# A change to a kernel

A Trainium2 kernel in Tile. Each change is traced through the code before it is run; then its result is given, and at the end why.

## The inputs

From the reference program:

~~~python
D_MODEL = 1024
BATCH = 1
SEQ = 1024
DEPTH = 4
N_MIXERS = 3
EPS = 1e-6
N_GLA = (DEPTH + 2) // 3
N_SGU = (DEPTH + 1) // 3
N_FOX = DEPTH // 3
GLA_HEADS = 4
GLA_DK = D_MODEL // (2 * GLA_HEADS)
GLA_DV = D_MODEL // GLA_HEADS
GLA_KD = GLA_HEADS * GLA_DK
GLA_VD = GLA_HEADS * GLA_DV
GLA_RANK = 16
GLA_NORMALIZER = 16.0
GLA_CHUNK = 64
GLA_IN = 2 * GLA_KD + 2 * GLA_VD + GLA_RANK
SGU_WIDTH = D_MODEL
SGU_GROUPS = 4
SGU_GDIM = SGU_WIDTH // SGU_GROUPS
SGU_CHUNK = 128
SGU_IN = 3 * SGU_WIDTH
FOX_HEADS = 16
FOX_DH = 64
FOX_AD = FOX_HEADS * FOX_DH
FOX_BLOCK = 128
FOX_IN = 4 * FOX_AD + FOX_HEADS
FORGET_BIAS_INIT = 2.0
kernel_name = "hybrid_gla_sgu_fox_trunk"
_drawn_inputs = setup_inputs
def setup_inputs(seed: int = 0) -> dict:
    key = jax.random.key(seed)
    ks = jax.random.split(key, 32)
    D = D_MODEL
    nrm = lambda k, shape, s: jax.random.normal(k, shape, jnp.float32) * s
    return {
        "x": nrm(ks[0], (BATCH, SEQ, D), 1.0),
        "c": nrm(ks[1], (BATCH, D), 1.0),
        "norm_pre_g": 1.0 + nrm(ks[2], (DEPTH, D), 0.1),
        "norm_post_g": 1.0 + nrm(ks[3], (DEPTH, D), 0.1),
        "w_mod": nrm(ks[4], (DEPTH, D, 3 * D), D ** -0.5),
        "b_mod": nrm(ks[5], (DEPTH, 3 * D), 0.01),
        "gla_w_in": nrm(ks[6], (N_GLA, D, GLA_IN), D ** -0.5),
        "gla_w_a2": nrm(ks[7], (N_GLA, GLA_RANK, GLA_KD), GLA_RANK ** -0.5),
        "gla_b_a": nrm(ks[8], (N_GLA, GLA_KD), 0.1),
        "gla_g_head": 1.0 + nrm(ks[9], (N_GLA, GLA_HEADS, GLA_DV), 0.1),
        "gla_w_out": nrm(ks[10], (N_GLA, GLA_VD, D), GLA_VD ** -0.5),
        "sgu_w_in": nrm(ks[11], (N_SGU, D, SGU_IN), D ** -0.5),
        "sgu_ln_g": 1.0 + nrm(ks[12], (N_SGU, SGU_WIDTH), 0.1),
        "sgu_ln_b": nrm(ks[13], (N_SGU, SGU_WIDTH), 0.1),
        "sgu_w_s": nrm(ks[14], (N_SGU, SGU_GROUPS, SGU_CHUNK, SGU_CHUNK), SGU_CHUNK ** -0.5),
        "sgu_b_s": 1.0 + nrm(ks[15], (N_SGU, SGU_GROUPS, SGU_CHUNK), 0.1),
        "sgu_w_out": nrm(ks[16], (N_SGU, SGU_WIDTH, D), SGU_WIDTH ** -0.5),
        "fox_w_in": nrm(ks[17], (N_FOX, D, FOX_IN), D ** -0.5),
        "fox_b_f": FORGET_BIAS_INIT + nrm(ks[18], (N_FOX, FOX_HEADS), 0.1),
        "fox_g_q": 1.0 + nrm(ks[19], (N_FOX, FOX_DH), 0.1),
        "fox_g_k": 1.0 + nrm(ks[20], (N_FOX, FOX_DH), 0.1),
        "fox_w_out": nrm(ks[21], (N_FOX, FOX_AD, D), FOX_AD ** -0.5),
    }
def setup_inputs(seed=0):
    import zlib
    import numpy as np
    out = dict(_drawn_inputs(seed))
    spreads = {}
    factors = {'fox_b_f': 25.896, 'fox_g_q': 2.889, 'fox_g_k': 2.991}
    for name, (base, spread) in spreads.items():
        noise = np.random.default_rng([zlib.crc32(name.encode()), seed]).standard_normal(out[name].shape)
        drawn = base * np.exp(spread * noise) if base else spread * noise
        out[name] = __import__('jax').numpy.asarray(drawn.astype(out[name].dtype))
    for name, factor in factors.items():
        out[name] = (out[name] * factor).astype(out[name].dtype)
    return out
~~~

## The kernel

This version passes the check below. Parts that the changes do not touch are left out, as marked.

~~~python
from contextlib import ExitStack
import concourse.bass as bass
import concourse.tile as tile
from concourse import mybir
from concourse.masks import make_identity
from concourse._compat import with_exitstack
F32 = mybir.dt.float32
F32R = mybir.dt.float32r
U8 = mybir.dt.uint8
AF = mybir.ActivationFunctionType
ALU = mybir.AluOpType
AX = mybir.AxisListType
P = 128
SEQ = 1024
D = 1024
NT = SEQ // P
KT = D // P
EPS = 1e-6
BIG = 1.0e30
GLA_H, GLA_DK, GLA_DV = 4, 128, 256
LEVELS = (64, 32, 16, 8, 4, 2, 1)
FOX_H, FOX_DH = 16, 64
class Trunk:
    def __init__(self, ctx, tc, a, out, layers):
        self.tc, self.nc, self.a, self.out, self.layers = tc, tc.nc, a, out, layers
        PS = bass.MemoryType.PSUM
        pool = lambda name, bufs, **kw: ctx.enter_context(tc.tile_pool(name=name, bufs=bufs, **kw))
        self.cp = pool("const", 1)
        self.hp = pool("hp", 1)
        self.wp = pool("wp", 8)
        self.sp = pool("sp", 31)
        self.tp = pool("tp", 2)
        self.mp = pool("mp", 4)
        self.pj = pool("pj", 3, space=PS)
        self.pm = pool("pm", 3, space=PS)
        self.pb = pool("pb", 2, space=PS)
        self.dp = pool("dp", 1, space=bass.MemoryType.DRAM)
        self.n = 0
        self.bg = []
        self.wseq, self.wdone, self.wnext = [], [], 0
        self.filler, self.pace, self.due = [], 1, 0
        self.last = {}
    def nm(self, s):
        self.n += 1
        return f"{s}_{self.n}"
    def s2(self, shape, dt=F32):
        return self.sp.tile([P] + shape, dt, tag="s2", name=self.nm("s2"))
    def s2f(self, shape, dt=F32):
        return self.sp.tile([P] + shape, dt, tag="s2", name=self.nm("s2"))
    def small(self, shape, dt=F32, tag="sm", bufs=None):
        return self.mp.tile([P] + shape, dt, tag=tag, name=self.nm(tag), bufs=bufs)
    def ps(self, tag="pj"):
        p = {"pj": self.pj, "pm": self.pm, "pb": self.pb}[tag]
        return p.tile([P, 512], F32, tag=tag, name=self.nm(tag))
    def setup(self):
        nc, cp, a = self.nc, self.cp, self.a
        self.ident = cp.tile([P, P], F32, name="ident")
        make_identity(nc, self.ident)
        self.ones = cp.tile([P, P], F32, name="ones")
        nc.vector.memset(self.ones, 1.0)
        self.zero = cp.tile([P, 4], F32, name="zero")
        nc.vector.memset(self.zero, 0.0)
        self.half = cp.tile([P, 8], F32, name="neghalf")
        nc.vector.memset(self.half, -0.5)
        self.junk = cp.tile([P, 256], mybir.dt.bfloat16, name="junk")
        L = a["norm_pre_g"].shape[0]
        rows = cp.tile([P, P], F32, name="rows")
# ... lines 68 to 70 left out
        def put(key, ap, cnt):
            nonlocal n
            nc.sync.dma_start(out=rows[n:n + cnt, 0:ap.shape[1]], in_=ap)
            self.vcol[key] = n
            n += cnt
# ... lines 76 to 89 left out
        self.vec = cp.tile([P, P], F32, name="vec")
        nc.vector.tensor_copy(self.vec, pt[:, 0:P])
        c0 = self.vcol["c"]
        th = cp.tile([P, KT], F32, name="cth")
        nc.scalar.activation(th, self.vec[:, c0:c0 + KT], AF.Tanh, scale=0.5)
        nc.vector.scalar_tensor_tensor(th, th, 1.0, self.vec[:, c0:c0 + KT], op0=ALU.add, op1=ALU.mult)
        self.cond = cp.tile([P, KT], F32, name="cond")
        nc.vector.tensor_scalar(self.cond, th, 0.5, None, op0=ALU.mult)
        g0 = self.vcol["ghead"]
        self.ghalf = cp.tile([P, 16], F32, name="ghalf")
        nc.vector.tensor_scalar(self.ghalf, self.vec[:, g0:g0 + 16], 0.5, None, op0=ALU.mult)
        self.hTh = self.hp.tile([P, KT, SEQ], F32R, name="hTh")
        self.hTl = self.hp.tile([P, KT, SEQ], F32R, name="hTl")
        self.xd = [self.dp.tile([SEQ, D], F32, name=f"xd{i}") for i in range(max(1, len(self.layers) - 1))]
        self.yd = [self.dp.tile([SEQ, D], F32, name=f"yd{i}") for i in range(len(self.layers))]
# ... lines 105 to 107 left out
    def masks(self):
        nc, cp = self.nc, self.cp
        self.lmask = cp.tile([P, len(LEVELS), P], U8, name="lmask")
        self.upper = cp.tile([P, P], F32, name="upper")
        nc.gpsimd.affine_select(out=self.upper, in_=self.ones, pattern=[[1, P]], compare_op=ALU.is_ge, fill=0.0, base=-1,
                                channel_multiplier=-1)
        same = [self.ones]
        for s in LEVELS:
            m = self.s2([P])
            v = m.rearrange("p (b s) -> p b s", s=s)
            nc.gpsimd.affine_select(out=v, in_=self.ones.rearrange("p (b s) -> p b s", s=s), pattern=[[-s, P // s], [0, s]],
                                    compare_op=ALU.is_ge, fill=0.0, base=0, channel_multiplier=1)
            nc.gpsimd.affine_select(out=v, in_=v, pattern=[[s, P // s], [0, s]], compare_op=ALU.is_ge, fill=0.0,
                                    base=s - 1, channel_multiplier=-1)
            same.append(m)
        for li in range(len(LEVELS)):
            nc.vector.tensor_tensor(self.lmask[:, li, :], same[li], same[li + 1], op=ALU.subtract)
        self.cmix = cp.tile([P, 2, P], F32, name="cmix")
        nc.gpsimd.memset(self.cmix, 0.0)
    def mod_pieces(self, l, cols, wide=False):
        nc, a = self.nc, self.a
        if cols[0] < 4 and self.G[l] is None:
            self.G[l] = self.cp.tile([P, KT], F32, name=f"G{l}")
            self.SH[l] = self.cp.tile([P, KT], F32, name=f"SH{l}")
        elif cols[0] >= 4:
            self.gg[l] = self.cp.tile([P, D], F32, tag="gg", name=f"gg{l}", bufs=1)
        G, SH, gg = self.G[l], self.SH[l], self.gg[l]
        pieces = []
        def col(j):
            st = {}
            def begin():
                acc = self.sp.tile([P, 512], F32, tag="md", name=self.nm("md"), bufs=3)
                nc.gpsimd.memset(acc, 0.0)
                nc.sync.dma_start(out=acc[0:1, :], in_=a["b_mod"][l:l + 1, j * 512:(j + 1) * 512])
                st["acc"] = acc
                if wide:
                    st["pt"] = self.ps("pb")
                    nc.tensor.matmul(st["pt"][:, 0:4], self.ident, self.zero, start=True, stop=False)
            def step(kp):
                w = []
                if wide:
                    wt = self.wp.tile([P, 2, 512], F32, tag="whl", name=self.nm("md2"))
                    self.last["sp"] = nc.sync.dma_start(out=wt, in_=a["w_mod"][l, 2 * kp * P:(2 * kp + 2) * P, j * 512:(j + 1) * 512]
                                      .rearrange("(i p) n -> p i n", p=P))
                    w = [wt[:, i, :] for i in range(2)]
                else:
                    for i in range(2):
                        w.append(self.sp.tile([P, 512], F32, tag="md", name=self.nm("md"), bufs=3))
                for i in range(2):
                    kt = 2 * kp + i
                    if wide and kp % 2 and i:
                        for c in range(4):
                            nc.tensor.matmul(st["pt"][:, c:c + 1], w[i][:, c * P:(c + 1) * P], self.cond[:, kt:kt + 1],
                                             start=False, stop=False)
                        continue
                    if not wide:
                        nc.sync.dma_start(out=w[i], in_=a["w_mod"][l, kt * P:(kt + 1) * P, j * 512:(j + 1) * 512])
                    ins = nc.vector.scalar_tensor_tensor(st["acc"], w[i], self.cond[:, kt:kt + 1], st["acc"],
                                                         op0=ALU.mult, op1=ALU.add)
                    if not wide:
                        self.tc.keep_in_program_order(ins)
            def finish():
                acc = st["acc"]
                if j < 4:
                    pt = st["pt"] if wide else self.ps("pm")
                    for i in range(4):
                        nc.tensor.matmul(pt[:, i:i + 1], acc[:, i * P:(i + 1) * P], self.ones[:, 0:1],
                                         start=not wide, stop=not wide or i == 3)
                    k0 = (j % 2) * 4
                    if j < 2:
                        nc.vector.tensor_copy(SH[:, k0:k0 + 4], pt[:, 0:4])
                    else:
                        g0 = self.vcol["gpre"] + l * KT + k0
                        nc.vector.scalar_tensor_tensor(G[:, k0:k0 + 4], pt[:, 0:4], 1.0, self.vec[:, g0:g0 + 4],
                                                       op0=ALU.add, op1=ALU.mult)
                else:
                    cs = (j - 4) * 512
                    gp = self.s2([512])
                    nc.sync.dma_start(out=gp, in_=a["norm_post_g"][l:l + 1, cs:cs + 512].partition_broadcast(P))
                    pt = self.ps("pm")
                    nc.tensor.matmul(pt, self.ones, acc, start=True, stop=True)
                    nc.vector.tensor_tensor(gg[:, cs:cs + 512], pt, gp, op=ALU.mult)
            pieces.append(lambda: (begin(), step(0)))
            for kp in range(1, 4):
                pieces.append((lambda kp: lambda: step(kp))(kp))
            pieces.append(finish)
        for j in cols:
            col(j)
        return pieces
    def background(self, n):
        for _ in range(min(n, len(self.bg))):
            self.bg.pop(0)()
    def load_w(self, srcs):
        nc = self.nc
        ncol = sum(s.shape[1] for s in srcs)
        parts = []
        for p4 in range(2):
            raw = self.wp.tile([P, 4, ncol], F32, tag="wraw", name=self.nm("wraw"), bufs=2)
# ... lines 206 to 211 left out
            hi = self.wp.tile([P, 4, ncol], F32R, tag="whl", name=self.nm("whi"))
            lo = self.wp.tile([P, 4, ncol], F32R, tag="whl", name=self.nm("wlo"))
            nc.scalar.copy(hi, raw)
            nc.gpsimd.tensor_tensor(lo, raw, hi.bitcast(F32), op=ALU.subtract)
            parts.append((hi, lo))
        return lambda kt: (parts[kt // 4][0][:, kt % 4, :], parts[kt // 4][1][:, kt % 4, :])
    def plan(self, srcs):
        self.wseq.append(srcs)
    def getw(self, ahead=1):
        while len(self.wdone) < min(self.wnext + 1 + ahead, len(self.wseq)):
            self.wdone.append(self.load_w(self.wseq[len(self.wdone)]))
        w = self.wdone[self.wnext]
        self.wnext += 1
        return w
    def mm3(self, ps, lh, ll, rh, rl, first, last):
        nc = self.nc
        nc.tensor.matmul(ps, lh, rh, start=first, stop=False)
        nc.tensor.matmul(ps, lh, rl, start=False, stop=False)
        nc.tensor.matmul(ps, ll, rh, start=False, stop=last)
    def proj_tok(self, w, t, ncol, c0=0):
        ps = self.ps("pj")
        ts = slice(t * P, (t + 1) * P)
        for kt in range(KT):
            wh, wl = w(kt)
            self.mm3(ps[:, 0:ncol], self.hTh[:, kt, ts], self.hTl[:, kt, ts],
                     wh[:, c0:c0 + ncol], wl[:, c0:c0 + ncol], kt == 0, kt == KT - 1)
        return ps
    def tick(self):
        self.due += self.pace
        while self.due >= 1:
            self.due -= 1
            self.step()
    def step(self):
        while self.filler and next(self.filler[0], self) is self:
            self.filler.pop(0)
    def drain(self):
        while self.filler:
            self.step()
        self.due = 0
    def fill(self, gen, pace=1):
        self.filler.append(gen)
        self.pace = pace
    def proj_feat(self, w, c0, hf, between=None):
        ps = self.ps("pj")
        ts = slice(hf * 512, (hf + 1) * 512)
        for kt in range(KT):
            wh, wl = w(kt)
            self.mm3(ps, wh[:, c0:c0 + P], wl[:, c0:c0 + P], self.hTh[:, kt, ts], self.hTl[:, kt, ts],
                     kt == 0, kt == KT - 1)
            if between is not None and kt == 3:
                between()
        return ps
    def rsq(self, ss, n, scale, bias=EPS):
        nc = self.nc
        r = self.small([n], tag=f"r{n}")
        nc.gpsimd.tensor_scalar(r, ss, scale, bias, op0=ALU.mult, op1=ALU.add)
        nc.gpsimd.tensor_tensor(r, r, self.half[:, 0:1].to_broadcast([P, n]) if n > 8 else self.half[:, 0:n], op=ALU.pow)
        return r
    def entry_n(self, xt, inplace=False):
        nc = self.nc
        ss = self.small([1], tag="ss1")
        if inplace:
            xn = xt
            nc.scalar.activation(self.s2([D], mybir.dt.bfloat16), xt, AF.Square, accum_out=ss)
        else:
            xn = self.tp.tile([P, D], F32, tag="x", name=self.nm("xn"), bufs=4)
            nc.scalar.activation(xn, xt, AF.Square, accum_out=ss)
        r = self.rsq(ss, 1, 1.0 / D)
        nc.vector.tensor_scalar(xn, xt, r, None, op0=ALU.mult)
        return xn
    def entry_a(self, xn):
        nc = self.nc
        pts = []
        for k4 in range(2):
            pt = self.ps("pm")
            for i in range(4):
                kt = k4 * 4 + i
                nc.tensor.transpose(pt[:, i * P:(i + 1) * P], xn[:, kt * P:(kt + 1) * P], self.ident)
            pts.append(pt)
        return pts
    def entry_b(self, l, t, k4, src, h32):
        nc = self.nc
        G, SH = self.G[l], self.SH[l]
# ... lines 295 to 307 left out
    def entry(self, l, t, xn):
        for k4, pt in enumerate(self.entry_a(xn)):
            self.entry_b(l, t, k4, pt, self.s2([4, P]))
    def plan_out(self, w_out):
        for _ in range(2):
            for cb in range(4):
                self.plan([w_out[:, cb * 256:(cb + 1) * 256]])
    def out_proj(self, li, l, x_src):
        nc = self.nc
        nxt = self.layers[li + 1] if li + 1 < len(self.layers) else None
        for hf in range(2):
            o = [[self.s2([512]) for _ in range(2)] for _ in range(4)]
            ss = [self.small([4], tag="so4", bufs=8) for _ in range(4)]
            for cb in range(4):
                w = self.getw()
                for t in range(4):
                    ps = self.proj_tok(w, hf * 4 + t, 256)
                    with self.tc.high_priority():
                        nc.vector.tensor_tensor(o[t][cb // 2][:, (cb % 2) * 256:(cb % 2) * 256 + 256], ps[:, 0:256],
                                                self.gg[l][:, cb * 256:(cb + 1) * 256], op=ALU.mult)
                        nc.scalar.activation(self.junk, ps[:, 0:256], AF.Square, accum_out=ss[t][:, cb:cb + 1])
                    self.tick()
                self.background(1)
            self.drain()
            self.background(len(self.bg))
            self.fill(self.post(li, nxt, hf, o, ss, x_src))
        if nxt is None:
            self.drain()
    def post(self, li, nxt, hf, o, ss, x_src):
        nc = self.nc
        dst = self.out if nxt is None else self.xd[li]
        def load(t):
            xt = self.tp.tile([P, D], F32, tag="x", name=self.nm("x"), bufs=4)
            nc.sync.dma_start(out=xt, in_=x_src[(hf * 4 + t) * P:(hf * 4 + t + 1) * P, :])
            return xt
        def head(t, xt):
            tt = hf * 4 + t
            s1 = self.small([1], tag="ss1")
            nc.vector.reduce_sum(s1, ss[t], axis=AX.X)
            r = self.rsq(s1, 1, 1.0 / D)
            for c in range(2):
                cs = slice(c * 512, (c + 1) * 512)
                nc.vector.scalar_tensor_tensor(xt[:, cs], o[t][c], r, xt[:, cs], op0=ALU.mult, op1=ALU.add)
            nc.sync.dma_start(out=dst[tt * P:(tt + 1) * P, :], in_=xt)
            return None if nxt is None else self.entry_n(xt)
        def tail(t, xn):
            if nxt is not None:
                self.entry(nxt, hf * 4 + t, xn)
# ... lines 356 to 368 left out
    def split_feat(self, li, hf, kept, kts=range(KT)):
        nc = self.nc
        ts = slice(hf * 512, (hf + 1) * 512)
        for kt in kts:
            if kt in kept:
                y = kept[kt][hf]
            else:
                y = self.s2([512])
                nc.sync.dma_start(out=y, in_=self.yd[li][kt * P:(kt + 1) * P, ts])
            nc.scalar.copy(self.hTh[:, kt, ts], y)
            e = nc.vector if kt % 2 else nc.gpsimd
            e.tensor_tensor(self.hTl[:, kt, ts], y, self.hTh[:, kt, ts].bitcast(F32), op=ALU.subtract)
            yield
    def split_tok(self, li, t, kept, yscale):
        nc = self.nc
        ts = slice(t * P, (t + 1) * P)
        ya, yb = self.s2([512]), self.s2([256])
        nc.sync.dma_start(out=ya, in_=self.yd[li][ts, 0:512])
        nc.sync.dma_start(out=yb, in_=self.yd[li][ts, 512:768])
        for k4 in range(2):
            pt = self.ps("pm")
            for i in range(4):
                kt = k4 * 4 + i
                if kt < 4:
                    src = ya[:, kt * P:(kt + 1) * P]
                elif kt < 6:
                    src = yb[:, (kt - 4) * P:(kt - 3) * P]
                else:
                    src = kept[:, t % 2, (kt - 6) * P:(kt - 5) * P]
                nc.tensor.transpose(pt[:, i * P:(i + 1) * P], src, self.ident)
            ks = slice(k4 * 4, k4 * 4 + 4)
            y32 = self.s2([4, P])
            nc.vector.tensor_tensor(y32, pt.rearrange("p (k t) -> p k t", t=P),
                                    yscale[:, ks].unsqueeze(2).to_broadcast([P, 4, P]), op=ALU.mult)
            nc.scalar.copy(self.hTh[:, ks, ts], y32)
            nc.gpsimd.tensor_tensor(self.hTl[:, ks, ts], y32, self.hTh[:, ks, ts].bitcast(F32), op=ALU.subtract)
    def gla(self, li, l, x_src):
        nc, a = self.nc, self.a
        j = l // 3
        w_in, w_out = a["gla_w_in"][j], a["gla_w_out"][j]
        QO, KO, VO, ZO, AO = 0, 512, 1024, 2048, 3072
        R = 16
        q, k, v, b, o, r = {}, {}, {}, {}, {}, {}
        def plan_v(h):
            self.plan([w_in[:, VO + h * 256:VO + (h + 1) * 256]] + ([w_in[:, AO:AO + R]] if h == 0 else []))
        def plan_qk(h):
            self.plan([w_in[:, QO + h * P:QO + (h + 1) * P], w_in[:, KO + h * P:KO + (h + 1) * P]])
        def plan_z(h):
            self.plan([w_in[:, ZO + h * 256:ZO + (h + 1) * 256]])
        def do_v(h, w, hf):
            ncol = 256 + R if h == 0 else 256
            if h == 0:
                al = self.small([4, R], tag="al")
            for t in range(hf * 4, hf * 4 + 4):
                ps = self.proj_tok(w, t, ncol)
                if t % 2 == 0:
                    v[h, t // 2] = self.s2([2, 256])
                with self.tc.high_priority():
                    nc.scalar.copy(v[h, t // 2][:, t % 2, :], ps[:, 0:256])
                if h == 0:
                    nc.vector.tensor_copy(al[:, t % 4, :], ps[:, 256:256 + R])
                self.tick()
            if h == 0:
                pt = self.ps("pm")
                for t in range(4):
                    nc.tensor.transpose(pt[0:R, t * P:(t + 1) * P], al[:, t, :], self.ident)
                nc.scalar.copy(alT[hf][0:R], pt[0:R, :])
                nc.vector.tensor_tensor(alT[hf][32:32 + R], pt[0:R, :], alT[hf][0:R].bitcast(F32), op=ALU.subtract)
                nc.scalar.copy(alT[hf][64:64 + R], pt[0:R, :])
        def do_qk(h, w, hf):
            qk = self.tp.tile([P, 2, 512], F32, tag="x", name=self.nm("qk"), bufs=4)
            q[h, hf], k[h, hf] = qk[:, 0, :], qk[:, 1, :]
            ps = self.proj_feat(w, 0, hf, self.tick)
            with self.tc.high_priority():
                nc.scalar.activation(q[h, hf], ps, AF.Copy, scale=GLA_DK ** -0.5)
            self.tick()
            ps = self.proj_feat(w, P, hf, self.tick)
            with self.tc.high_priority():
                nc.vector.tensor_copy(k[h, hf], ps)
            self.tick()
        def decay(hs, hf):
            lg = []
            for h in hs:
                ba = self.vec[:, self.vcol["ba"] + j * 4 + h:self.vcol["ba"] + j * 4 + h + 1]
                ps = self.ps("pm")
                nc.tensor.matmul(ps, wa[0:96, h * P:(h + 1) * P], alT[hf][0:96], start=True, stop=True)
                t1, mn = self.s2([512]), self.s2([512])
                nc.scalar.activation(t1, ps, AF.Abs, bias=ba)
                nc.vector.tensor_scalar(mn, ps, ba, 0.0, op0=ALU.add, op1=ALU.min)
                lg.append((t1, mn))
            yield
            for t1, mn in lg:
                nc.scalar.activation(t1, t1, AF.Exp, scale=-1.0)
            yield
            for t1, mn in lg:
                self.tc.keep_in_program_order(nc.scalar.activation(t1, t1, AF.Ln, bias=1.0))
            yield
            for h, (t1, mn) in zip(hs, lg):
                nc.vector.tensor_tensor(mn, mn, t1, op=ALU.subtract)
                b[h, hf] = t1
                for c in range(4):
                    cs = slice(c * P, (c + 1) * P)
                    nc.vector.tensor_tensor_scan(t1[:, cs], self.ones, mn[:, cs], 0.0, op0=ALU.mult, op1=ALU.add)
            yield
        IS = 1.0 / 16.0
        yscale = self.ghalf[:, j * 8:j * 8 + 8]
        state = {}
        def mix(h, hf):
            qh, kh, bh = q[h, hf], k[h, hf], b[h, hf]
            c3 = lambda ap: ap.rearrange("p (c t) -> p c t", t=P)
            qe, qk, ke = self.s2([512]), self.s2([512]), self.s2([512])
            nc.scalar.activation(qe, bh, AF.Exp, scale=IS)
            ebl = self.small([4], tag="ebl")
            nc.vector.tensor_copy(ebl, c3(qe)[:, :, P - 1])
            nc.gpsimd.tensor_tensor(qe, qe, qh, op=ALU.mult)
            nc.vector.tensor_tensor(c3(ke), c3(bh)[:, :, P - 1:P].to_broadcast([P, 4, P]), c3(bh), op=ALU.subtract)
            nc.scalar.activation(ke, ke, AF.Exp, scale=IS)
            yield
            nc.gpsimd.tensor_tensor(qk, qh, kh, op=ALU.mult)
            nc.gpsimd.tensor_tensor(ke, ke, kh, op=ALU.mult)
            yield
            def level(n, s):
                et = self.s2([512])
                view = lambda ap: ap.rearrange("p (n s) -> p n s", s=2 * s)
                half = lambda ap: ap.rearrange("p (m n s) -> p m n s", m=2, s=2 * s)
                ev, bv, kv = view(et), view(bh), view(kh)
                ew, b4, q4 = half(et)[:, ::-1, :, s:], half(bh), half(qh)
                nb = 512 // (2 * s)
                nc.vector.tensor_tensor(ew, b4[:, :, :, s:], b4[:, :, :, s - 1:s].to_broadcast([P, 2, nb // 2, s]),
                                        op=ALU.subtract)
                if s > 1:
                    nc.vector.tensor_tensor(ev[:, :, 0:s], bv[:, :, s - 1:s].to_broadcast([P, nb, s]), bv[:, :, 0:s],
                                            op=ALU.subtract)
                    nc.scalar.activation(et, et, AF.Exp, scale=IS)
                    nc.gpsimd.tensor_tensor(ev[:, :, 0:s], ev[:, :, 0:s], kv[:, :, 0:s], op=ALU.mult)
                else:
                    nc.scalar.activation(ev[:, :, 1:2], ev[:, :, 1:2], AF.Exp, scale=IS)
                    nc.gpsimd.tensor_copy(ev[:, :, 0:1], kv[:, :, 0:1])
                nc.vector.tensor_tensor(ew, ew, q4[:, :, :, s:], op=ALU.mult)
                return et
            cm = self.cmix
            lps = {}
            def scores(n, et):
                if n % 2 == 0:
                    lps[0] = self.ps("pb").rearrange("p (l i t) -> p l i t", l=2, t=P)
                lp = lps[0]
                for i in range(2):
                    nc.tensor.matmul(lp[:, n % 2, i, :], et[:, i * P:(i + 1) * P], et[:, (i + 2) * P:(i + 3) * P],
                                     start=True, stop=True)
                for i in range(2):
                    nc.vector.copy_predicated(cm[:, i, :], self.lmask[:, n, :], lp[:, n % 2, i, :])
            ets = {}
            LAG = 3
            for n in range(len(LEVELS) + LAG):
                if n < len(LEVELS):
                    ets[n] = level(n, LEVELS[n])
                if n == 5:
                    pa = self.ps("pm")
                    for c in range(4):
                        nc.tensor.matmul(pa[:, c:c + 1], qk[:, c * P:(c + 1) * P], self.ones[:, 0:1], start=True, stop=True)
                    a0 = self.small([4], tag="a0")
                    nc.vector.tensor_copy(a0, pa[:, 0:4])
                if n == 6:
                    pt = self.ps("pm")
                    for c in range(4):
                        nc.tensor.transpose(pt[:, c * P:(c + 1) * P], ke[:, c * P:(c + 1) * P], self.ident)
                    keT = self.s2([4, P])
                    nc.scalar.copy(keT.rearrange("p c d -> p (c d)"), pt)
                if n >= LAG:
                    scores(n - LAG, ets.pop(n - LAG))
                yield
            at = self.s2([4, P])
            nc.gpsimd.affine_select(out=at[:, 0:2, :], in_=cm, pattern=[[0, 2], [1, P]], compare_op=ALU.is_ge, fill=0.0,
                                    base=-1, channel_multiplier=-1)
            pt = self.ps("pm")
            for i in range(2):
                nc.tensor.transpose(pt[:, i * P:(i + 1) * P], cm[:, i, :], self.ident)
            nc.vector.tensor_tensor(at[:, 2:4, :], pt[:, 0:256].rearrange("p (i t) -> p i t", t=P),
                                    self.upper[:, None, :].to_broadcast([P, 2, P]), op=ALU.mult)
            yield
            ss = self.small([4], tag="ss4")
            for c in range(4):
# ... lines 551 to 553 left out
                if cg < NT - 1:
                    pu = self.ps("pm")
                    nc.tensor.matmul(pu[:, 0:256], keT[:, c, :], vt, start=True, stop=True)
                    sn = self.tp.tile([P, 256], F32, tag="st", name=self.nm("st"), bufs=2)
                    if cg == 0:
                        nc.vector.tensor_copy(sn, pu[:, 0:256])
                    else:
                        nc.vector.scalar_tensor_tensor(sn, state[h], ebl[:, c:c + 1], pu[:, 0:256],
                                                       op0=ALU.mult, op1=ALU.add)
                po = self.ps("pm")
                if cg > 0:
                    nc.tensor.matmul(po[:, 0:256], qe[:, c * P:(c + 1) * P], state[h], start=True, stop=False)
                nc.tensor.matmul(po[:, 0:256], at[:, c, :], vt, start=cg == 0, stop=True)
                state[h] = sn
                nc.vector.scalar_tensor_tensor(vt, vt, a0[:, c:c + 1], po[:, 0:256], op0=ALU.mult, op1=ALU.add)
                nc.scalar.activation(self.junk[:, 0:256], vt, AF.Square, accum_out=ss[:, c:c + 1])
                if c == 3:
                    r[h, hf] = self.rsq(ss, 4, 1.0 / GLA_DV)
                yield
        def gate(h):
            w = self.getw()
# ... lines 575 to 584 left out
                    nc.sync.dma_start(
                        out=self.yd[li][(t - 1) * P:(t + 1) * P, h * 256:(h + 1) * 256].rearrange("(i p) n -> p i n", p=P),
                        in_=o[h, t // 2])
                self.tick()
                if h == GLA_H - 1 and t >= 2:
                    self.split_tok(li, t - 2, o[h, t // 2 - 1], yscale)
            self.background(3)
        order = [("v", 1), ("qk", 1), ("v", 2), ("qk", 2), ("z", 0), ("v", 3), ("qk", 3), ("z", 1), ("z", 2), ("z", 3)]
        plan_v(0)
        plan_qk(0)
        for kind, h in order:
            {"v": plan_v, "qk": plan_qk, "z": plan_z}[kind](h)
        self.plan_out(w_out)
        self.begin()
        wr, wa = self.s2([512]), self.s2([512], F32R)
        nc.gpsimd.memset(wr[0:96], 0.0)
        for i in range(3):
            nc.sync.dma_start(out=wr[32 * i:32 * i + R], in_=a["gla_w_a2"][j])
        nc.scalar.copy(wa[0:96], wr[0:96])
        nc.vector.tensor_tensor(wa[64:64 + R], wr[64:64 + R], wa[64:64 + R].bitcast(F32), op=ALU.subtract)
        alT = [self.s2([512], F32R) for _ in range(2)]
        for t in alT:
            nc.gpsimd.memset(t[0:96].bitcast(F32), 0.0)
        def steps():
            for h in range(GLA_H):
                for hf in range(2):
                    yield from mix(h, hf)
                if h == 0:
                    for hf in range(2):
                        yield from decay((2, 3), hf)
        wv, wq = self.getw(), self.getw()
        for hf in range(2):
            do_v(0, wv, hf)
            do_qk(0, wq, hf)
            self.drain()
            for _ in decay((0, 1), hf):
                pass
        self.fill(steps(), 2)
        for kind, h in order:
            if kind == "z":
                if h == GLA_H - 1:
                    self.drain()
                gate(h)
            else:
                w = self.getw()
                for hf in range(2):
                    (do_v if kind == "v" else do_qk)(h, w, hf)
                self.background(3)
        for t in (6, 7):
            self.split_tok(li, t, o[GLA_H - 1, 3], yscale)
        self.out_proj(li, l, x_src)
    def sgu(self, li, l, x_src):
        nc, a = self.nc, self.a
        j = l // 3
        w_in, w_out = a["sgu_w_in"][j], a["sgu_w_out"][j]
        v = [[None, None] for _ in range(NT)]
        st = [self.small([2, 6], tag="bn", bufs=NT) for _ in range(NT)]
        def do_v(g, w, t):
            ps = self.proj_tok(w, t, 256)
            if g % 2 == 0:
                v[t][g // 2] = self.s2([512])
            nc.scalar.activation(v[t][g // 2][:, (g % 2) * 256:(g % 2) * 256 + 256], ps[:, 0:256], AF.Gelu_apprx_tanh)
            if g % 2 == 1:
                nc.vector.bn_stats(st[t][:, g // 2, :], v[t][g // 2])
            self.tick()
        def norm(t):
            mv = self.small([2], tag="mv")
            nc.vector.bn_aggr(mv, st[t])
            r = self.rsq(mv[:, 1:2], 1, 1.0)
            for c in range(2):
                nc.vector.tensor_scalar(v[t][c], v[t][c], mv[:, 0:1], r, op0=ALU.subtract, op1=ALU.mult)
                nc.gpsimd.tensor_tensor(v[t][c], v[t][c], lg[c], op=ALU.mult)
                nc.gpsimd.tensor_tensor(v[t][c], v[t][c], lb[c], op=ALU.add)
        blk = lambda c0: self.plan([w_in[:, c0:c0 + 256]])
        for g in range(4):
# ... lines 660 to 666 left out
        for hf in range(2):
# ... lines 668 to 672 left out
        nc.sync.dma_start(out=wm, in_=a["sgu_w_s"][j].rearrange("g t s -> t g s"))
        nc.gpsimd.affine_select(out=wm, in_=wm, pattern=[[0, 4], [-1, P]], compare_op=ALU.is_ge, fill=0.0, base=0,
                                channel_multiplier=1)
        wsT = self.s2([4, P])
# ... lines 677 to 688 left out
        for g in (2, 3):
            w = self.getw()
            for t in range(NT):
                do_v(g, w, t)
                if g == 3:
                    norm(t)
            self.background(3)
        for g in range(4):
            y = {}
            w = self.getw()
            for fb in range(2):
                y[fb] = [self.s2([512]) for _ in range(2)]
                for hf in range(2):
                    ps = self.proj_feat(w, fb * P, hf)
                    nc.scalar.activation(y[fb][hf], ps, AF.Gelu_apprx_tanh)
            self.background(3)
            for fb in range(2):
                c0 = (g % 2) * 256 + fb * P
                for hf in range(2):
                    pm = self.ps("pb")
                    for n in range(4):
                        nc.tensor.matmul(pm[:, n * P:(n + 1) * P], v[hf * 4 + n][g // 2][:, c0:c0 + P], wsT[:, g, :],
                                         start=True, stop=True)
                    mx = self.s2([4, P])
                    nc.vector.tensor_tensor(mx, pm.rearrange("p (n t) -> p n t", t=P),
                                            bsb[:, g].to_broadcast([P, 4, P]), op=ALU.add)
                    yt = y[fb][hf]
                    nc.gpsimd.tensor_tensor(yt, yt, mx.rearrange("p n t -> p (n t)"), op=ALU.mult)
            if g == 3:
                kept = {6: y[0], 7: y[1]}
                self.fill(self.split_feat(li, 0, kept), 4)
            self.zgate(li, self.getw(), g, y, g == 3)
            self.background(3)
        self.drain()
        self.fill(self.split_feat(li, 1, kept), 1)
        self.out_proj(li, l, x_src)
    def zgate(self, li, w, g, y, keep):
        nc = self.nc
        for hf in range(2):
            for fb in range(2):
                ps = self.proj_feat(w, fb * P, hf)
                th = self.s2([512])
                with self.tc.high_priority():
                    self.silu2(th, ps)
                yt = y[fb][hf]
                nc.vector.scalar_tensor_tensor(yt, yt, 0.5, th, op0=ALU.mult, op1=ALU.mult)
                if not keep:
                    f0 = g * 256 + fb * P
                    nc.sync.dma_start(out=self.yd[li][f0:f0 + P, hf * 512:(hf + 1) * 512], in_=yt)
                elif hf:
                    self.tick()
    def fox(self, li, l, x_src):
# ... lines 741 to 743 left out
        AD = FOX_H * FOX_DH
        nfd = self.dp.tile([FOX_H, SEQ], F32, name=f"nf{l}")
        nfT = [self.s2([512])[0:FOX_H] for _ in range(2)]
        mneg = self.cp.tile([P, P], F32, name=f"mneg{l}")
        nc.gpsimd.memset(mneg, 0.0)
        nc.gpsimd.affine_select(out=mneg, in_=mneg, pattern=[[-1, P]], compare_op=ALU.is_ge, fill=-BIG,
                                base=0, channel_multiplier=1)
        gq = self.small([1], tag="gq", bufs=1)
        nc.vector.tensor_scalar(gq, self.vec[:, self.vcol["gq"]:self.vcol["gq"] + 1], FOX_DH ** -0.5, None, op0=ALU.mult)
        gk = self.vec[:, self.vcol["gk"]:self.vcol["gk"] + 1]
        bf = self.vec[0:FOX_H, self.vcol["bf"]:self.vcol["bf"] + 1]
        def forget(hf, al):
# ... lines 756 to 761 left out
            nc.vector.tensor_scalar(mn, f, bf, 0.0, op0=ALU.add, op1=ALU.min)
            nc.scalar.activation(t1, t1, AF.Exp, scale=-1.0)
            nc.scalar.activation(t1, t1, AF.Ln, bias=1.0)
            nc.vector.tensor_tensor(t1, t1, mn, op=ALU.subtract)
            for c in range(4):
                c0 = c * P
# ... lines 768 to 771 left out
        def do_v(g, w, hf):
            al = self.small([4, 16], tag="al") if g == 0 else None
            for pb in range(2):
                v[2 * g + pb, hf] = self.s2([4, P])
            for t in range(4):
                ps = self.proj_tok(w, hf * 4 + t, 272 if g == 0 else 256)
                with self.tc.high_priority():
                    nc.scalar.copy(v[2 * g, hf][:, t, :], ps[:, 0:P])
                    nc.vector.tensor_copy(v[2 * g + 1, hf][:, t, :], ps[:, P:256])
                if g == 0:
                    nc.vector.tensor_copy(al[:, t, :], ps[:, 256:272])
                self.tick()
            if g == 0:
                forget(hf, al)
        def do_qk(p, w, hf):
            r = qk[p, hf] = [None, None]
            for t in range(4):
                ps = self.proj_tok(w, hf * 4 + t, 256)
                if t % 2 == 0:
                    r[t // 2] = self.s2([2, 256])
                with self.tc.high_priority():
                    nc.scalar.copy(r[t // 2][:, t % 2, :], ps[:, 0:256])
                self.tick()
            ss = self.small([4, 4], tag="ssq")
            for i in range(2):
                sq = self.s2([2, 256])
                nc.gpsimd.tensor_tensor(sq, r[i], r[i], op=ALU.mult)
                nc.vector.reduce_sum(ss[:, 2 * i:2 * i + 2, :], sq.rearrange("p i (h d) -> p i h d", d=FOX_DH), axis=AX.X)
            rs = self.rsq(ss.rearrange("p t h -> p (t h)"), 16, 1.0 / FOX_DH).rearrange("p (t h) -> p t h", h=4)
            for i in range(2):
                rv = r[i].rearrange("p i (h d) -> p i h d", d=FOX_DH)
                nc.vector.tensor_tensor(rv, rv, rs[:, 2 * i:2 * i + 2, :].unsqueeze(3).to_broadcast([P, 2, 4, FOX_DH]),
                                        op=ALU.mult)
        def do_z(p, w):
            for hf in range(2):
                ps = self.proj_feat(w, 0, hf, self.tick)
                y[p, hf] = self.s2([512])
                with self.tc.high_priority():
                    self.silu2(y[p, hf], ps)
                self.tick()
        own, oth = (slice(0, 64), slice(64, P)), (slice(64, P), slice(0, 64))
        def flip(src, c0, scale):
            pt = self.ps("pm")
            for t in range(4):
                nc.tensor.transpose(pt[:, t * P:(t + 1) * P], src[t // 2][:, t % 2, c0:c0 + P], self.ident)
            hi = [self.s2([512], F32R) for _ in range(2)]
            for i in range(2):
                nc.scalar.activation(hi[i][own[i]], pt[own[i]], AF.Copy, scale=scale[own[i]])
            return pt, hi
        def flip_q(src):
            pt, hi = flip(src, 0, gq)
            lo = self.s2([512], F32R)
            for i in range(2):
                nc.vector.scalar_tensor_tensor(lo[own[i]], pt[own[i]], gq[own[i]], hi[i][own[i]].bitcast(F32),
                                               op0=ALU.mult, op1=ALU.subtract)
                nc.vector.tensor_copy(hi[i][oth[i]], hi[i][own[i]].bitcast(F32))
            return hi + [lo]
        def flip_k(src):
            pt, hi = flip(src, P, gk)
            for i in range(2):
                nc.vector.scalar_tensor_tensor(hi[i][oth[i]], pt[own[i]], gk[own[i]], hi[i][own[i]].bitcast(F32),
                                               op0=ALU.mult, op1=ALU.subtract)
            return hi
        ks, qs, nf = {}, {}, {}
        def prep(p, hf):
            for hb in range(2):
                nf[p, hf, hb] = self.s2([512])
                nc.sync.dma_start(out=nf[p, hf, hb],
                                  in_=nfd[2 * p + hb:2 * p + hb + 1, hf * 512:(hf + 1) * 512].partition_broadcast(P))
            ks[p, hf] = flip_k(qk[p, hf])
            qs[p, hf] = flip_q(qk[p, hf])
        def weigh(p, ib, hb):
# ... lines 844 to 846 left out
            e = self.tp.tile([P, D], F32, tag="x", name=self.nm("p"), bufs=4)
# ... lines 848 to 888 left out
        def apply(p, ib, pts):
            hf, qc = ib // 4, slice((ib % 4) * P, (ib % 4 + 1) * P)
            po = self.ps("pm")
            for jb in range(ib + 1):
                for hb in range(2):
                    nc.tensor.matmul(po[own[hb], 0:P], v[p, jb // 4][:, jb % 4, hb * 64:hb * 64 + 64],
                                     pts[hb][jb // 4][:, (jb % 4) * P:(jb % 4 + 1) * P], start=jb == 0, stop=jb == ib)
            yt = y[p, hf]
            nc.vector.scalar_tensor_tensor(yt[:, qc], po[:, 0:P], 0.5, yt[:, qc], op0=ALU.mult, op1=ALU.mult)
            if ib % 4 == 3 and p < NP - 1:
                nc.sync.dma_start(out=self.yd[li][p * P:(p + 1) * P, hf * 512:(hf + 1) * 512], in_=yt)
        def steps(units):
            es, pts = {}, {}
            for n in range(len(units) + LAG):
                if n < len(units):
                    p, ib, hb = units[n]
                    if hb == 0 and ib % 4 == 0:
                        prep(p, ib // 4)
                    es[n] = weigh(p, ib, hb)
                if n >= LAG:
                    p, ib, hb = units[n - LAG]
                    pts[hb] = turn(ib, hb, es.pop(n - LAG))
                    if hb:
                        apply(p, ib, pts)
                yield
        LAG = 2
        NP = FOX_H // 2
# ... lines 916 to 928 left out
        v, qk, y = {}, {}, {}
        wv, wq = self.getw(), self.getw()
        for hf in range(2):
# ... lines 932 to 956 left out
    def silu2(self, dst, ps):
        nc = self.nc
        nc.scalar.activation(dst, ps, AF.Tanh, scale=0.5)
        nc.vector.scalar_tensor_tensor(dst, dst, 1.0, ps, op0=ALU.add, op1=ALU.mult)
    def load_x(self, t):
        xt = self.tp.tile([P, D], F32, tag="x", name=self.nm("x"), bufs=4)
        self.nc.sync.dma_start(out=xt, in_=self.a["x"][0, t * P:(t + 1) * P, :])
        return xt
    def begin(self):
        if self.begun:
            return
        self.begun = True
        nc = self.nc
        l = self.layers[0]
        raw, xts = [], self.xts + [self.load_x(t) for t in range(2, 4)]
        def first(t):
            raw.append([])
            for pt in self.entry_a(self.entry_n(xts[t], True)):
                raw[t].append(self.s2([4, P]))
                nc.scalar.copy(raw[t][-1].rearrange("p k t -> p (k t)"), pt)
        for n, (k4, j) in enumerate(((0, 0), (0, 2), (1, 1), (1, 3))):
            for pc in self.mod_pieces(l, (j,), True):
                pc()
            if n == 0:
                for t in range(4):
                    first(t)
            if n == 1:
                self.wdone.append(self.load_w(self.wseq[0]))
            if n % 2:
                for t in range(4):
                    r = raw[t][k4]
                    self.entry_b(l, t, k4, r.rearrange("p k t -> p (k t)"), r)
        for e in ("sp", "gpsimd"):
            self.gates.enter_context(self.tc.issue_after(self.last[e].ins))
        def rest():
            xts = [self.load_x(t) for t in range(4, NT)]
            prev = None
            for t in range(4):
                xn = self.entry_n(xts[t], True)
                yield
                if prev is not None:
                    self.entry(l, 3 + t, prev)
                    yield
                prev = xn
            self.entry(l, 7, prev)
            yield
        self.fill(rest())
        self.masks()
# ... lines 1005 to 1018 left out
def trunk(ctx, tc, a, out, layers=(0, 1, 2, 3)):
    Trunk(ctx, tc, a, out, layers).run()
_INS = ["x", "c", "norm_pre_g", "norm_post_g", "w_mod", "b_mod", "gla_w_in", "gla_w_a2", "gla_b_a", "gla_g_head",
        "gla_w_out", "sgu_w_in", "sgu_ln_g", "sgu_ln_b", "sgu_w_s", "sgu_b_s", "sgu_w_out", "fox_w_in", "fox_b_f",
        "fox_g_q", "fox_g_k", "fox_w_out"]
def kernel(**inputs):
# ... lines 1025 to 1029 left out
    for name in _INS:
        v = _np.ascontiguousarray(inputs[name])
        arrays[f"in_{name}"] = v
        a[name] = nc.dram_tensor(f"in_{name}", v.shape, mybir.dt.from_np(v.dtype), kind="ExternalInput").ap()
    out = nc.dram_tensor("out_0", (1, SEQ, D), F32, kind="ExternalOutput").ap()
# ... lines 1035 to 1039 left out
~~~

## The check

Each version is built for the chip and then run in the instruction-level simulator with its race detector on. The run must end, and the outputs must be finite and agree with the reference within bounds. A version can fail by a data race, a semaphore race, a deadlock, NaN or inf, wrong values, a read of memory that it has not written, or a refusal by the build. The simulator fills memory that was never written with NaN and refuses most reads of bytes that still belong to an earlier tile. Tile gives a tile its slot at its first write; tiles of one tag take their slots in the order in which the code first writes them, while other ready work may be reordered; a deadlock over slots is found when the kernel is built.

## Change 1, to the kernel above

~~~diff
--- before.py
+++ after.py
@@ -28,7 +28,7 @@
         self.cp = pool("const", 1)
         self.hp = pool("hp", 1)
         self.wp = pool("wp", 8)
-        self.sp = pool("sp", 31)
+        self.sp = pool("sp", 30)
         self.tp = pool("tp", 2)
         self.mp = pool("mp", 4)
         self.pj = pool("pj", 3, space=PS)
@@ -132,11 +132,11 @@
         elif cols[0] >= 4:
             self.gg[l] = self.cp.tile([P, D], F32, tag="gg", name=f"gg{l}", bufs=1)
         G, SH, gg = self.G[l], self.SH[l], self.gg[l]
-        pieces = []
+        pieces, ends = [], []
         def col(j):
             st = {}
             def begin():
-                acc = self.sp.tile([P, 512], F32, tag="md", name=self.nm("md"), bufs=3)
+                acc = self.sp.tile([P, 512], F32, tag="md", name=self.nm("md"), bufs=4)
                 nc.gpsimd.memset(acc, 0.0)
                 nc.sync.dma_start(out=acc[0:1, :], in_=a["b_mod"][l:l + 1, j * 512:(j + 1) * 512])
                 st["acc"] = acc
@@ -152,7 +152,7 @@
                     w = [wt[:, i, :] for i in range(2)]
                 else:
                     for i in range(2):
-                        w.append(self.sp.tile([P, 512], F32, tag="md", name=self.nm("md"), bufs=3))
+                        w.append(self.sp.tile([P, 512], F32, tag="md", name=self.nm("md"), bufs=4))
                 for i in range(2):
                     kt = 2 * kp + i
                     if wide and kp % 2 and i:
@@ -188,9 +188,13 @@
                     nc.tensor.matmul(pt, self.ones, acc, start=True, stop=True)
                     nc.vector.tensor_tensor(gg[:, cs:cs + 512], pt, gp, op=ALU.mult)
             pieces.append(lambda: (begin(), step(0)))
+            if ends:
+                pieces.append(ends.pop())
             for kp in range(1, 4):
                 pieces.append((lambda kp: lambda: step(kp))(kp))
-            pieces.append(finish)
+            ends.append(finish)
+            if wide or j == cols[-1]:
+                pieces.append(ends.pop())
         for j in cols:
             col(j)
         return pieces
@@ -437,14 +441,14 @@
                 nc.scalar.copy(alT[hf][64:64 + R], pt[0:R, :])
         def do_qk(h, w, hf):
             qk = self.tp.tile([P, 2, 512], F32, tag="x", name=self.nm("qk"), bufs=4)
-            q[h, hf], k[h, hf] = qk[:, 0, :], qk[:, 1, :]
             ps = self.proj_feat(w, 0, hf, self.tick)
             with self.tc.high_priority():
-                nc.scalar.activation(q[h, hf], ps, AF.Copy, scale=GLA_DK ** -0.5)
+                nc.scalar.activation(qk[:, 0, :], ps, AF.Copy, scale=GLA_DK ** -0.5)
             self.tick()
             ps = self.proj_feat(w, P, hf, self.tick)
             with self.tc.high_priority():
-                nc.vector.tensor_copy(k[h, hf], ps)
+                nc.vector.tensor_copy(qk[:, 1, :], ps)
+            q[h, hf], k[h, hf] = qk[:, 0, :], qk[:, 1, :]
             self.tick()
         def decay(hs, hf):
             lg = []
@@ -477,16 +481,7 @@
             qh, kh, bh = q[h, hf], k[h, hf], b[h, hf]
             c3 = lambda ap: ap.rearrange("p (c t) -> p c t", t=P)
             qe, qk, ke = self.s2([512]), self.s2([512]), self.s2([512])
-            nc.scalar.activation(qe, bh, AF.Exp, scale=IS)
             ebl = self.small([4], tag="ebl")
-            nc.vector.tensor_copy(ebl, c3(qe)[:, :, P - 1])
-            nc.gpsimd.tensor_tensor(qe, qe, qh, op=ALU.mult)
-            nc.vector.tensor_tensor(c3(ke), c3(bh)[:, :, P - 1:P].to_broadcast([P, 4, P]), c3(bh), op=ALU.subtract)
-            nc.scalar.activation(ke, ke, AF.Exp, scale=IS)
-            yield
-            nc.gpsimd.tensor_tensor(qk, qh, kh, op=ALU.mult)
-            nc.gpsimd.tensor_tensor(ke, ke, kh, op=ALU.mult)
-            yield
             def level(n, s):
                 et = self.s2([512])
                 view = lambda ap: ap.rearrange("p (n s) -> p n s", s=2 * s)
@@ -522,13 +517,24 @@
             for n in range(len(LEVELS) + LAG):
                 if n < len(LEVELS):
                     ets[n] = level(n, LEVELS[n])
-                if n == 5:
+                if n == 1:
+                    nc.scalar.activation(qe, bh, AF.Exp, scale=IS)
+                    nc.vector.tensor_copy(ebl, c3(qe)[:, :, P - 1])
+                    nc.vector.tensor_tensor(c3(ke), c3(bh)[:, :, P - 1:P].to_broadcast([P, 4, P]), c3(bh), op=ALU.subtract)
+                    nc.scalar.activation(ke, ke, AF.Exp, scale=IS)
+                if n == 2:
+                    nc.gpsimd.tensor_tensor(qk, qh, kh, op=ALU.mult)
+                if n == 3:
+                    nc.gpsimd.tensor_tensor(ke, ke, kh, op=ALU.mult)
+                if n == 4:
+                    nc.gpsimd.tensor_tensor(qe, qe, qh, op=ALU.mult)
+                if n == 7:
                     pa = self.ps("pm")
                     for c in range(4):
                         nc.tensor.matmul(pa[:, c:c + 1], qk[:, c * P:(c + 1) * P], self.ones[:, 0:1], start=True, stop=True)
                     a0 = self.small([4], tag="a0")
                     nc.vector.tensor_copy(a0, pa[:, 0:4])
-                if n == 6:
+                if n == 8:
                     pt = self.ps("pm")
                     for c in range(4):
                         nc.tensor.transpose(pt[:, c * P:(c + 1) * P], ke[:, c * P:(c + 1) * P], self.ident)
@@ -588,7 +594,7 @@
                 self.tick()
                 if h == GLA_H - 1 and t >= 2:
                     self.split_tok(li, t - 2, o[h, t // 2 - 1], yscale)
-            self.background(3)
+            self.background(4)
         order = [("v", 1), ("qk", 1), ("v", 2), ("qk", 2), ("z", 0), ("v", 3), ("qk", 3), ("z", 1), ("z", 2), ("z", 3)]
         plan_v(0)
         plan_qk(0)
@@ -619,7 +625,7 @@
             self.drain()
             for _ in decay((0, 1), hf):
                 pass
-        self.fill(steps(), 2)
+        self.fill(steps(), 1.8)
         for kind, h in order:
             if kind == "z":
                 if h == GLA_H - 1:
@@ -629,7 +635,7 @@
                 w = self.getw()
                 for hf in range(2):
                     (do_v if kind == "v" else do_qk)(h, w, hf)
-                self.background(3)
+                self.background(4)
         for t in (6, 7):
             self.split_tok(li, t, o[GLA_H - 1, 3], yscale)
         self.out_proj(li, l, x_src)
@@ -692,7 +698,7 @@
                 do_v(g, w, t)
                 if g == 3:
                     norm(t)
-            self.background(3)
+            self.background(4)
         for g in range(4):
             y = {}
             w = self.getw()
@@ -701,7 +707,7 @@
                 for hf in range(2):
                     ps = self.proj_feat(w, fb * P, hf)
                     nc.scalar.activation(y[fb][hf], ps, AF.Gelu_apprx_tanh)
-            self.background(3)
+            self.background(4)
             for fb in range(2):
                 c0 = (g % 2) * 256 + fb * P
                 for hf in range(2):
@@ -718,7 +724,7 @@
                 kept = {6: y[0], 7: y[1]}
                 self.fill(self.split_feat(li, 0, kept), 4)
             self.zgate(li, self.getw(), g, y, g == 3)
-            self.background(3)
+            self.background(4)
         self.drain()
         self.fill(self.split_feat(li, 1, kept), 1)
         self.out_proj(li, l, x_src)
~~~

### Trace

1. The hunks, in order.
- `pool("sp", 31)` becomes 30: one slot fewer for tag `s2`.
- `md` tiles, `bufs=3` becomes 4, for `acc` and for the two `w` tiles; a list `ends` is added.
- `finish` of a column moves behind step 0 of the next column, unless `wide` or last.
- `do_qk`: `q[h, hf], k[h, hf]` are bound after both copies; the copies write `qk[:, 0, :]` and `qk[:, 1, :]`.
- `mix`: the head with two yields goes; its work moves to n = 1, 2, 3, 4. `pa` moves from n = 5 to 7, the `ke` transposes from 6 to 8.
- `fill(steps(), 2)` becomes 1.8; six calls of `background(3)` in `gla` and `sgu` become 4, one of them in `gate`.

2. Space. Every printed `s2` tile is at most 2048 B per partition (512 F32, or 1024 bf16), and `md` is 2048 B. Before: 31 + 3 = 34 slots. After: 30 + 4 = 34 slots. The pool keeps its size, so SBUF room does not change.

3. Are four `md` slots enough for the delayed `finish`? Pieces for cols (4, 5): begin4 and step0, step1, step2, step3, begin5 and step0, finish4, step1, step2, step3, finish5. At begin5 the live tile is acc4. Then acc5, w0 and w1 are first written: four. step1 of column 5 comes after finish4, so acc4 is free, and the w tiles rotate through what is left. The two w tiles of step3 of column 4 are last read by its own `scalar_tensor_tensor`, earlier in program order. With three slots w1 would wait on finish4, written after it; the fourth slot removes that.

4. Do the closures still name the right column? `finish` reads `st` and `j` of its own call `col(j)`, and `ends.pop()` runs while the list is built, so it pops the previous column's function. The list has at most one entry. Wide calls pass one column each: `ends` is emptied at once and the order is the old one. The last column is flushed by `j == cols[-1]`. Each column still gives five pieces.

5. Does the background rate harm anything? `gla` calls `background` four times in `gate` and six times in the `v`/`qk` branch: room for 40 pieces instead of 30. One `gg` set is 10 pieces and a `G`/`SH` set is 20. What `run` puts in `bg` is left out. Pieces come in list order, only earlier, and `out_proj` still empties the list. A `gg` is complete at piece 10 in either order, and the two finishes write disjoint columns of `gg`.

6. Is `q[h, hf]` bound before `mix` looks it up? A missing key would stop the build. A `mix` now yields 10 times in the level loop, once after `at`, four times over c: 15. `steps()` therefore runs mix(0,0) on steps 1-15, mix(0,1) on 16-30, the two decays of four yields on 31-38, mix(1,0) from 39, mix(1,1) from 54, mix(2,0) from 69, mix(2,1) from 84, mix(3,0) from 99, mix(3,1) from 114, ending at 128. Ticks after the fill: v1 1-8, qk1 9-16, v2 17-24, qk2 25-32, z0 33-40, v3 41-48, qk3 49-56, z1 57-64, z2 65-72.
- mix(1,0): step 39 falls at tick 22 (39.6); qk1 ended at 16.
- mix(2,0): step 69 at tick 39 (70.2); qk2 ended at 32.
- mix(3,0): step 99 at tick 55 (99.0), or 56 if the sum rounds below 1. `q[3,0]` is bound before tick 52.
- mix(3,1): step 114 at tick 64 (115.2); `q[3,1]` is bound before tick 56.
Every `v[h, *]` is made earlier than its `q`, and `b` for heads 2 and 3 comes by step 38. The first lookup with the least room has three ticks.

7. Are mixes ready for their gates? gate(0) starts after 32 ticks, step 57; mix(0) ended at 30. gate(1) starts after step 100; mix(1) ended at 68. gate(2) starts after step 115; mix(2) ended at 98. gate(3) follows `self.drain()`. So `r[h, hf]` exists in each case. Part of `gate` is left out.

8. The `r4` tag has four slots, and `r` lives from `rsq` to the gate. At tick 38 r[0,1] and r[1,*] are live: three, r[0,0] having left earlier in z0. r[2,0] comes at step 83, tick 47, after gate(0). r[2,1] comes at step 98, tick 55: four. r[3,0] comes at step 113, tick 63, inside gate(1) after its seventh token tile. If the gate reads `r[1,0]` for tiles 0-3 only, as its pairing suggests, three are live. r[3,1] at step 128, tick 72: r[2,*], r[3,0], r[3,1] is four at most. No fifth tile is demanded.

9. Data order in the moved block. `ebl` is copied from `qe` at n = 1, before `qe` is multiplied by `qh` at n = 4; the exponential it needs is still unscaled. `ke` gets the difference and the exp at n = 1, `kh` at n = 3, and is transposed at n = 8. `qk` is written at n = 2 and read at n = 7. `qe` is next read in the c loop. `range(7 + 3)` reaches 9, so n = 7 and n = 8 both run, and `a0` and `keT` exist before the c loop. `bh` is not written by `level`. The GpSimd operands are all SBUF tiles, and the moved VectorE and ScalarE forms are unchanged.

10. Cross-engine reads: `qe` is written by ScalarE, copied by VectorE, then rewritten by GpSimd. Tile tracks these as RAW and WAR by tile access, and every operand is a pool tile reached by its own name, so the waits follow the moved instructions. `ke` likewise.

11. Tag `x`, four slots for the `qk` tiles. qk[2,0] is first written after tick 25 (step 45); q[0,0] was last read by level 6, step 7. qk[3,0] follows tick 49 (step 88); q[1,0] ends at step 45. qk[3,1] follows tick 53 (step 95); q[1,1] ends at 60. No wait points forward.

12. Are 30 `s2` slots enough? In `gla`, around tick 32: v 12, b 5, mix 7 (`qe`, `qk`, `ke`, four `et`) = 24; z0 adds one or two and a `gp` one: about 27. At z1: v 12, b about 2, mix 7, gate about 2: 23. `decay` for hf 1: v 10, b and temporaries 8, `wa` and `alT[1]` 2: 20. The later start of `qe`, `ke` and `qk` lowers the first steps. In `sgu`: v 16, about two constants, y 4, `mx`, `th`, `gp`: about 25, or about 24 with `lg` and `lb` during `norm`. Both stay under 30.

13. `fox` loses the same slot with no relief. `prep` makes 7 tiles per half plus `qk`, v, `y` and what `turn` allocates. `turn` is left out, so its peak cannot be formed; this remains the open risk, a deadlock over slots.

14. PSUM: `pa` and `pt` at n = 7 and 8 take `pm` slots, as before, and each is read in its own block; `scores` uses `pb`. In the delayed `finish` the `pm` tile is read at once. Two live tiles share no bank under Tile.

15. Weighing: no certain fault is found. The riskiest new access is the late-bound `q[3,0]`, closed by step 99 at tick 55 against binding before tick 52. What remains is the slot count in `fox`, which the printed lines do not settle. The forecast is a pass, with deadlock as the alternative.

Verdict before the run: it passes the check (chance of passing: 77 in 100).

### Result

The version passed the check.

## Why change 1 passed

A near version read memory that it had not written, or went out of bounds:

~~~text
RuntimeError: Attempt to read data for sbuf tensor qk_517_3224 (id: 371) accessed memory that's potentially conflicting with
  - qk_226_1431 (line 443, id: 189)
~~~

From that version to this one:

~~~diff
--- before.py
+++ after.py
@@ -442,12 +442,12 @@
         def do_qk(h, w, hf):
             qk = self.tp.tile([P, 2, 512], F32, tag="x", name=self.nm("qk"), bufs=4)
-            q[h, hf], k[h, hf] = qk[:, 0, :], qk[:, 1, :]
             ps = self.proj_feat(w, 0, hf, self.tick)
             with self.tc.high_priority():
-                nc.scalar.activation(q[h, hf], ps, AF.Copy, scale=GLA_DK ** -0.5)
+                nc.scalar.activation(qk[:, 0, :], ps, AF.Copy, scale=GLA_DK ** -0.5)
             self.tick()
             ps = self.proj_feat(w, P, hf, self.tick)
             with self.tc.high_priority():
-                nc.vector.tensor_copy(k[h, hf], ps)
+                nc.vector.tensor_copy(qk[:, 1, :], ps)
+            q[h, hf], k[h, hf] = qk[:, 0, :], qk[:, 1, :]
             self.tick()
         def decay(hs, hf):
@@ -626,5 +626,5 @@
             for _ in decay((0, 1), hf):
                 pass
-        self.fill(steps(), 2)
+        self.fill(steps(), 1.8)
         for kind, h in order:
             if kind == "z":
~~~

The tight place is head 3. After this change `mix` yields 15 times (17 before), so `mix(3,0)` begins at step 99 of `steps()`. `do_qk(3, ·, 0)` runs ticks 49 to 52 after the fill.

In the near version the pace is 2, so tick 50 runs steps 99 and 100. Tick 50 follows the copy of q and precedes the copy `nc.vector.tensor_copy(k[h, hf], ps)`. `q[h, hf], k[h, hf]` were bound at the top, so the lookup succeeded and `level` read `kv` from a half not yet written. The message says so: `qk_517_3224` was read on bytes of `qk_226_1431`. Likely these are the tiles of `do_qk` for (3,0) and (1,0), since the tag has four slots.

Here `self.fill(steps(), 1.8)` puts step 99 at tick 55 (1.8 × 55 = 99; tick 54 reaches 97), after both copies. The late binding alone at pace 2 would be a missing key at tick 50 while building (not run); the pace is what keeps the order right. Tile orders a read only after writes already in the program, a rule taken from the code and message together.

The old mix put `mix(3,0)` at step 111, tick 56 at pace 2, so its early binding was safe.

On a chip. No chip run of this version is shown, and a pass in the simulator leaves that open.

The trace in hindsight. The forecast was right, and step 6 decided it: step 99 at tick 55, binding before tick 52. Recounted, all its lookups hold.

Step 1 is false: "six calls of `background(3)`" should be five, two in `gla` and three in `sgu`.

Step 3 is false in "With three slots w1 would wait on finish4": `step` writes `w[0]`, reads it in its `scalar_tensor_tensor`, and only then first writes `w[1]`, so with acc4 and acc5 live the two could take the third slot in turn. The fourth slot adds room; the printed order does not need it.

Step 6 names only a missing key as the danger; it does not say that the early binding allowed a read of an unwritten `k` half. Steps 7, 8 and 13 rested on left-out lines of `gate` and `turn`; step 12 was a rough count. The pass settles the slot doubt in `fox` and the `r4` doubt.

To carry over. When a generator interleaved with its producers loses yields, recount at which tick each consumer starts, and check that every half of the tile is written in program order before that tick, not merely that its name is bound.
